# A change to a kernel

A Trainium2 kernel in raw Bass. Each change is traced through the code before it is run; then its result is given, and at the end why.

## The inputs

From the reference program:

~~~python
D_MODEL = 1024
BATCH = 1
SEQ = 2048
DEPTH = 1
DEC_BATCH = 8
DEC_SEQ = 8
PAST_LEN = 4096
PAGE_SIZE = 128
SSM_WIDTH = D_MODEL // 2
SSM_GROUP = 16
N_SSM_GROUPS = SSM_WIDTH // SSM_GROUP
SSM_STATE = 64
ATTN_WIDTH = D_MODEL - SSM_WIDTH
HEAD_DIM = 64
N_HEADS = ATTN_WIDTH // HEAD_DIM
N_KV_HEADS = 2
GQA = N_HEADS // N_KV_HEADS
KV_WIDTH = N_KV_HEADS * HEAD_DIM
IN_WIDTH = SSM_WIDTH + ATTN_WIDTH + 2 * KV_WIDTH
WINDOW = 128
BLOCK = 128
NUM_BUCKETS = 32
MAX_DISTANCE = 128
N_EXPERT_GROUPS = 4
EXPERTS_PER_GROUP = 4
N_EXPERTS = N_EXPERT_GROUPS * EXPERTS_PER_GROUP
TOP_K = 2
D_EXPERT = 256
N_MOD = 6
EPS = 1e-6
NEG_INF = -1e30
kernel_name = "hymba_s5_swa_sink_hmoe_decode_step"
~~~

The reference program's inputs, by name, type and shape:

~~~text
x_prompt: float32 [1, 2048, 1024]
x_sample: float32 [8, 8, 1024]
cache_k: float32 [1, 8, 128, 2, 64]
cache_v: float32 [1, 8, 128, 2, 64]
state_ssm_re: float32 [1, 8, 32, 64]
state_ssm_im: float32 [1, 8, 32, 64]
c_prompt: float32 [1, 1024]
c_sample: float32 [8, 1024]
rel_bias_table: float32 [32, 8]
w_ada: float32 [1, 1024, 6144]
b_ada: float32 [1, 6144]
g_pre_mix: float32 [1, 1024]
g_post_mix: float32 [1, 1024]
g_pre_ffn: float32 [1, 1024]
g_post_ffn: float32 [1, 1024]
w_in: float32 [1, 1024, 1280]
ssm_lam_re: float32 [1, 32, 64]
ssm_lam_im: float32 [1, 32, 64]
ssm_log_dt: float32 [1, 32]
ssm_b_re: float32 [1, 32, 64, 16]
ssm_b_im: float32 [1, 32, 64, 16]
ssm_c_re: float32 [1, 32, 16, 64]
ssm_c_im: float32 [1, 32, 16, 64]
ssm_d: float32 [1, 512]
w_glu: float32 [1, 512, 512]
b_glu: float32 [1, 512]
attn_sinks: float32 [1, 8]
g_ssm_out: float32 [1, 512]
g_attn_out: float32 [1, 512]
w_out: float32 [1, 1024, 1024]
w_group_router: float32 [1, 1024, 4]
b_group_router: float32 [1, 4]
w_expert_router: float32 [1, 1024, 4, 4]
b_expert_router: float32 [1, 4, 4]
w_exp_gate: float32 [1, 16, 1024, 256]
w_exp_up: float32 [1, 16, 1024, 256]
w_exp_down: float32 [1, 16, 256, 1024]
~~~

## The kernel

This version passes the check below. Parts that the changes do not touch are left out, as marked.

~~~python
import math
from contextlib import ExitStack
import numpy as np
import concourse.bass as bass
from concourse import mybir
F32 = mybir.dt.float32
F32R = mybir.dt.float32r
BF16 = mybir.dt.bfloat16
I32 = mybir.dt.int32
U32 = mybir.dt.uint32
ALU = mybir.AluOpType
ACT = mybir.ActivationFunctionType
AX = mybir.AxisListType
P = 128
D = 1024
KD = D // P
SEQ = 2048
# ... lines 18 to 20 left out
NT = NPT + 1
TOK = NT * P
SW = 512
AW = 512
KVW = 128
INW = SW + AW + 2 * KVW
HD = 64
NG, GC, NST = 32, 16, 64
L = 8
NCH = SEQ // L
WIN = 128
NBUCKET = 32
NH, NKV, GQ = 8, 2, 4
NE, EPG, NEG_ = 16, 4, 4
# ... lines 35 to 56 left out
    def sb(self, name, shape, dt=F32):
        return self.stack.enter_context(self.nc.sbuf_tensor(f"{self.tag}_{name}", shape, dt))
    def ps(self, name, shape, dt=F32):
        return self.stack.enter_context(self.nc.psum_tensor(f"{self.tag}_{name}", shape, dt))
    def sem(self, name):
        return self.top.get(f"{self.tag}_{name}")
    def block(self):
        return self.stack.enter_context(self.nc.Block())
class Steps:
    def __init__(self, eng, sem):
        self.eng, self.sem, self.base, self.n = eng, sem, 0, 0
    def then(self, ins):
# ... lines 69 to 76 stand in the diff
    return nc.tensor.matmul(out, lo, w_hi, start=False, stop=final)
class InputWeights:
    def __init__(self, held):
        self.hi, self.lo = held.sb("hi", [P, KD, INW], F32R), held.sb("lo", [P, KD, INW], F32R)
        self.raw = None
        self.even, self.odd, self.rounded, self.rest = (held.sem(n) for n in ("w_even", "w_odd", "rounded", "rest"))
    def load(self, act, T, k):
        arrived = self.odd if k % 2 else self.even
        src, dst = T["w_in"][0, k * P:(k + 1) * P, :], self.raw[:, k % 2, :]
        q_in, q_at = (a[:, SW:SW + AW] for a in (src, dst))
        act.dma_start(dst[:, 0:SW], src[:, 0:SW]).then_inc(arrived, 16)
# ... lines 88 to 90 left out
        act.dma_start(dst[:, SW + AW:], src[:, SW + AW:]).then_inc(arrived, 16)
    def round(self, nc, act, T):
        self.load(act, T, 0)
        self.load(act, T, 1)
        for k in range(KD):
            act.wait_ge(self.odd if k % 2 else self.even, (k // 2 + 1) * 64)
            nc.scalar.activation(self.hi[:, k, :], self.raw[:, k % 2, :], ACT.Copy).then_inc(self.rounded, 1)
# ... lines 98 to 100 left out
    def subtract(self, nc, pool):
        for k in range(KD):
            pool.wait_ge(self.rounded, k + 1)
            nc.gpsimd.tensor_tensor(self.lo[:, k, :], self.raw[:, k % 2, :], self.hi[:, k, :].bitcast(F32), ALU.subtract).then_inc(self.rest, 1)
        pool.wait_ge(self.rest, KD)
def modulation(nc, T, top, win):
    NR = 1 + DB
    NCK = 6 * D // 512
    with Stage(nc, top, "mod") as s:
        c_in, c_act = s.sb("c_in", [NR, D]), s.sb("c_act", [NR, D])
        cT = s.sb("cT", [P, KD, NR])
        ident = s.sb("ident", [P, P])
# ... lines 113 to 121 left out
        folded, stored = s.sem("folded"), s.sem("stored")
# ... lines 123 to 125 left out
        def _(sp):
# ... lines 127 to 134 left out
            for h in range(2):
                for at, j in ((1, 0), (0, 1), (2, 2)):
                    sp.dma_start(T["mods"][:, 3 * h + at, :], mod[:, (3 * h + j) * D:(3 * h + j + 1) * D]).then_inc(stored, 16)
# ... lines 138 to 150 left out
        def _(pe):
            pe.sem_inc(mm_done, 2)
# ... lines 153 to 166 left out
        def _(dve):
            dve.sem_inc(ps_free, 2)
# ... lines 169 to 171 left out
            with dve.Fori(0, NCK // 2) as i:
                for par in range(2):
                    at = bass.ds((i * 2 + par) * 512, 512)
                    dve.wait_ge(mm_done, i * 2 + par + 3)
                    nc.vector.tensor_tensor(mod[:, at], ps_m[0:NR, par, :], mod[:, at], ALU.add).then_inc(mod_done, 1)
                    dve.wait_ge(mod_done, i * 2 + par + 1)
                    dve.sem_inc(ps_free, 1)
# ... lines 179 to 182 left out
def mod_row(T, row, r=0, n=P):
    return T["mods"][r, row, :].partition_broadcast(n)
def load_sample_mod(eng, T, dst, row, arrived):
    for b in range(2 * DB):
        eng.dma_start(dst[b * DT:(b + 1) * DT, :], mod_row(T, row, 1 + b % DB, DT)).then_inc(arrived, 16)
    return 2 * DB * 16
def projection(nc, T, top, win):
    with Stage(nc, top, "pj") as s:
        x, hn = s.sb("x", [P, 2, D]), s.sb("hn", [P, 2, D])
        hi, lo = s.sb("hi", [P, 2, KD, P], F32R), s.sb("lo", [P, 2, KD, P], F32R)
        proj, sq = s.sb("proj", [P, 2, INW]), s.sb("sq", [P, 2, D])
        mod = s.sb("mod", [P, 2, 2, D])
        ident = s.sb("ident", [P, P])
        st = s.sb("st", [P, 2, 4])
# ... lines 197 to 210 left out
        def _(sp):
            def load_x(t, par, arrived):
                sp.wait_ge(x_free, t + 1)
                sp.dma_start(x[:, par, :].unsqueeze(1), xp[:, bass.ds(t, 1), :]).then_inc(arrived, 16)
            def store(t, par, stored):
                sp.wait_ge(out_v, t * 2 + 4)
                sp.wait_ge(out_a, t + 2)
                sp.dma_start(pv[:, bass.ds(t, 1), :], proj[:, par, :].unsqueeze(1)).then_inc(stored, 16)
            sp.sem_inc(st_even, 16)
            sp.sem_inc(st_odd, 16)
# ... lines 221 to 242 left out
        def _(act):
            act.sem_inc(out_a, 1)
            def norm(t, par, arrived, n):
                act.wait_ge(arrived, n)
                nc.scalar.activation(sq[:, par, :], x[:, par, :], ACT.Square, accum_out=st[:, par, 0:1]).then_inc(squared, 1)
                act.wait_ge(meaned, t + 1)
                nc.scalar.activation(st[:, par, 2:3], st[:, par, 1:2], ACT.Sqrt).then_inc(rooted, 1)
            def move(t, par):
                act.wait_ge(t_done, t + 1)
                act.wait_ge(mm_done, t * 3)
                for h in range(2):
                    nc.scalar.activation(hi[:, par, 4 * h:4 * h + 4, :], ps_t[:, h, :].rearrange("p (k n) -> p k n", k=4),
                                         ACT.Copy).then_inc(moved_a, 1)
            def out(t, par, stored, n):
                act.wait_ge(mm_done, t * 3 + 4)
                act.wait_ge(stored, n)
                nc.scalar.activation(proj[:, par, 0:512], ps_m[:, 0, :], ACT.Copy).then_inc(out_a, 1)
# ... lines 260 to 274 left out
        def _(dve):
            dve.sem_inc(x_free, 2)
            dve.sem_inc(out_v, 2)
            def norm(t, par, kind):
                dve.wait_ge(squared, t + 1)
                nc.vector.tensor_scalar(st[:, par, 1:2], st[:, par, 0:1], 1.0 / D, EPS, ALU.mult, ALU.add).then_inc(meaned, 1)
                dve.wait_ge(rooted, t + 1)
                nc.vector.reciprocal(st[:, par, 3:4], st[:, par, 2:3]).then_inc(rstd_ready, 1)
# ... lines 283 to 287 left out
            def move(t, par):
                for h in range(2):
                    part = slice(4 * h, 4 * h + 4)
                    dve.wait_ge(moved_a, t * 2 + h + 1)
                    nc.vector.tensor_tensor(lo[:, par, part, :], ps_t[:, h, :].rearrange("p (k n) -> p k n", k=4),
                                            hi[:, par, part, :].bitcast(F32), ALU.subtract).then_inc(moved_v, 1)
# ... lines 294 to 316 left out
        def _(pe):
            def flip(t, par):
# ... lines 319 to 333 left out
            pe.sem_inc(mm_done, 3)
# ... lines 335 to 341 left out
REC = {}
_at = 0
for _n, _w in (("N", 192), ("T", 128), ("M", 128), ("MS", 128), ("COS", NCH), ("SIN", NCH), ("H0", DB)):
    REC[_n] = (_at, _w)
    _at += _w
RECW = _at + (-_at) % 8
# ... lines 348 to 354 left out
def s5_tables(nc, T, top):
    with Stage(nc, top, "st") as s:
        ident = s.sb("ident", [P, P])
        lam_in = s.sb("lam_in", [NG, 2, 2, NST])
        d_in, d_rep = s.sb("d_in", [NG, GC]), s.sb("d_rep", [NG, L, GC])
        c_in = s.sb("c_in", [P, 2, 4, 2, NST])
        h_in = s.sb("h_in", [P, 2, 2, 2, NST])
        sgn = s.sb("sgn", [P, 1])
        v = s.sb("v", [P, 40, NG])
        vi = s.sb("vi", [P, NG], I32)
        Bm, Cm = s.sb("Bm", [P, 2, NG, GC]), s.sb("Cm", [P, 2, NG, GC])
# ... lines 366 to 378 stand in the diff
        ps_h, ps_n, ps_k = s.ps("ps_h", [P, 2, 2, P]), s.ps("ps_n", [P, 2, 512]), s.ps("ps_k", [P, 2, 512])
        params, bc_in, flipped, sins, mats = s.sem("params"), s.sem("bc_in"), s.sem("flipped"), s.sem("sins"), s.sem("mats")
# ... lines 381 to 389 stand in the diff
        def V(name):
            return v[:, slots.setdefault(name, len(slots)), :]
        rec = T["rec"].rearrange("g q w -> q g w")
# ... lines 393 to 398 stand in the diff
            sp.dma_start(sgn[:, :], T["sgn"]).then_inc(params, 16)
            for h in range(2):
                sp.dma_start(lam_in[:, 0, h, :], T["ssm_lam_re"][0]).then_inc(params, 16)
# ... lines 402 to 404 left out
            for r, name in enumerate(("ssm_c_re", "ssm_c_im")):
# ... lines 406 to 408 left out
            for r, name in enumerate(("state_ssm_re", "state_ssm_im")):
                hv = T[name].rearrange("a (n b) g p -> (b g) (a n) p", n=2)
                for x in range(2):
                    sp.dma_start(h_in[:, :, x, r ^ x, :], hv).then_inc(params, 16)
            sp.wait_ge(kq_out, 8)
# ... lines 414 to 439 stand in the diff
            for r, name in enumerate(("ssm_b_re", "ssm_b_im")):
# ... lines 441 to 462 stand in the diff
            nc.scalar.activation(V("sin1"), V("red1"), ACT.Sin).then_inc(sins, 1)
            nc.scalar.activation(V("cos1"), V("cred1"), ACT.Sin).then_inc(sins, 1)
            nc.scalar.activation(V("sin8"), V("red8"), ACT.Sin).then_inc(sins, 1)
            nc.scalar.activation(V("cos8"), V("cred8"), ACT.Sin).then_inc(sins, 1)
            for g4 in range(8):
# ... lines 468 to 478 stand in the diff
            for r in range(2):
                nc.tensor.transpose(ps_a[:, r * NG:(r + 1) * NG], lam_in[:, r, :, :].rearrange("g h p -> g (h p)"), ident[0:NG, 0:NG])
            pe.wait_ge(d_copied, 1)
# ... lines 482 to 486 left out
                for x in range(2):
                    last = nc.tensor.transpose(ps_h[:, n, x, :], h_in[:, n, x, :, :].rearrange("q h p -> q (h p)"), ident[:, :])
            last.then_inc(flipped, 1)
# ... lines 490 to 496 stand in the diff
                    last = nc.tensor.transpose(ps_n[:, g4 % 2, n * P:(n + 1) * P], NB[:, g, :, :].rearrange("q j c -> q (j c)"), ident[:, :])
                last.then_inc(n_mm, 1)
                for n in range(4):
                    g = g4 * 4 + n
                    last = nc.tensor.matmul(ps_k[0:GC, g4 % 2, n * P:(n + 1) * P], NB[:, g, L - 1, :],
                                            CL[:, g, 0:L, :].rearrange("q t c -> q (t c)"), start=True, stop=True)
                last.then_inc(kq_mm, 1)
        @blk.vector
        def _(dve):
            st_ = Steps(dve, step)
            then = st_.then
            vec = nc.vector
            def ts(out, a, s1, s2, o1, o2):
                then(vec.tensor_scalar(out, a, s1, s2, o1, o2))
            def tt(out, a, b, op):
                then(vec.tensor_tensor(out, a, b, op))
            def stt(out, a, c, b, o1, o2):
                then(vec.scalar_tensor_tensor(out, a, c, b, o1, o2))
            def exp(out, x):
                k, f, p = V("k"), V("f"), V("p")
                ts(k, x, 1.0 / math.log(2.0), MAGIC, ALU.mult, ALU.add)
                ts(k, k, -MAGIC, -126.0, ALU.add, ALU.max)
                ts(k, k, 127.0, None, ALU.min, ALU.bypass)
                stt(f, k, -LN2_HI, x, ALU.mult, ALU.add)
                stt(f, k, -LN2_LO, f, ALU.mult, ALU.add)
                ts(p, f, 1.0 / 5040, 1.0 / 720, ALU.mult, ALU.add)
# ... lines 523 to 525 left out
                ts(k, k, 127.0, float(2 ** 23), ALU.add, ALU.mult)
                then(vec.tensor_copy(vi[:, :], k))
                stt(out, p, 1.0, vi[:, :].bitcast(F32), ALU.add, ALU.mult)
            def reduce_angle(name, a):
                n, r, c = V("k"), V("red" + name), V("cred" + name)
                ts(n, a, 1.0 / TAU, MAGIC, ALU.mult, ALU.add)
                ts(n, n, -MAGIC, None, ALU.add, ALU.bypass)
                stt(r, n, -TAU_1, a, ALU.mult, ALU.add)
                stt(r, n, -TAU_2, r, ALU.mult, ALU.add)
                stt(r, n, -TAU_3, r, ALU.mult, ALU.add)
                ts(r, r, PI_BELOW, -PI_BELOW, ALU.min, ALU.max)
# ... lines 537 to 543 stand in the diff
                then(vec.tensor_tensor(oim, ai, br, ALU.mult))
                then(vec.tensor_tensor(oim, oim, y, ALU.add))
                then(vec.tensor_copy(ore, x))
            dve.wait_ge(params, 16 * 16)
            for j in range(L):
# ... lines 549 to 551 left out
            lr, li, dcol = V("lr"), V("li"), V("dcol")
            then(vec.tensor_copy(lr, ps_a[:, 0:NG]))
            then(vec.tensor_copy(li, ps_a[:, NG:2 * NG]))
            then(vec.tensor_copy(dcol, ps_a[:, 2 * NG:3 * NG]))
            for r in range(2):
                then(vec.tensor_copy(Cm[:, r, :, :].rearrange("q g c -> q (g c)"), ps_c[:, r, :, :].rearrange("q n x -> q (n x)")))
# ... lines 558 to 561 left out
            ar, ai = V("ar"), V("ai")
            tt(ar, lr, V("dt"), ALU.mult)
            tt(ai, li, V("dt"), ALU.mult)
            reduce_angle("1", ai)
            ts(V("ai8"), ai, 8.0, None, ALU.mult, ALU.bypass)
            reduce_angle("8", V("ai8"))
            dve.sem_inc(reduced, 1)
            exp(V("r1"), ar)
            ts(V("ar8"), ar, 8.0, None, ALU.mult, ALU.bypass)
# ... lines 571 to 576 left out
            for m in (1, 2, 4):
                dst, src = slice(m + 1, 2 * m + 1), slice(1, m + 1)
                base = [pw[:, r, m, :].unsqueeze(1).broadcast_to([P, m, NG]) for r in range(2)]
                x, y = (t[:, 0:m * NG].rearrange("p (m g) -> p m g", m=m) for t in (t1, t2))
                cmul(pw[:, 0, dst, :], pw[:, 1, dst, :], pw[:, 0, src, :], pw[:, 1, src, :], base[0], base[1], x, y)
            lo, hi = slice(0, NST), slice(NST, P)
            then(vec.tensor_copy(PP[lo, :, :], pw[lo, 0, :, :]))
# ... lines 584 to 589 stand in the diff
            tt(den, lr, lr, ALU.mult)
            tt(x, li, li, ALU.mult)
            tt(den, den, x, ALU.add)
            then(vec.reciprocal(den, den))
# ... lines 594 to 598 left out
            tt(x, nr, li, ALU.mult)
            tt(fi, fi, x, ALU.subtract)
            tt(fi, fi, den, ALU.mult)
            dve.wait_ge(bc_in, 64)
# ... lines 603 to 623 stand in the diff
                then(vec.memset(E[:, 1, :, 0], 0.0))
                if first is None:
                    then(vec.tensor_copy(E[:, 0, :, 1], V("cos8")))
                    then(vec.tensor_copy(E[:, 1, :, 1], V("sin8")))
                else:
                    cmul(E[:, 0, :, 1], E[:, 1, :, 1], E1[:, 0, :, 8], E1[:, 1, :, 8], E1[:, 0, :, 8], E1[:, 1, :, 8],
                         t1[:, 0:NG], t2[:, 0:NG])
                for m in (0, 1, 2, 4, 8):
                    if m:
                        n = min(m, 15 - m)
                        dst, src = slice(m + 1, m + n + 1), slice(1, n + 1)
                        base = [E[:, r, :, m].unsqueeze(2).broadcast_to([P, NG, n]) for r in range(2)]
                        x, y = (t[:, 0:n * NG].rearrange("p (g m) -> p g m", g=NG) for t in (t1, t2))
                        cmul(E[:, 0, :, dst], E[:, 1, :, dst], E[:, 0, :, src], E[:, 1, :, src], base[0], base[1], x, y)
                    else:
                        n, dst = 1, slice(1, 2)
                        x, y = (t[:, 0:NG].rearrange("p (g m) -> p g m", g=NG) for t in (t1, t2))
                    er, ei = E[:, 0, :, dst], E[:, 1, :, dst]
                    tt(x, er, er, ALU.mult)
                    tt(y, ei, ei, ALU.mult)
                    tt(x, x, y, ALU.add)
# ... lines 645 to 658 stand in the diff
            tt(hpre[:, :, :], h0[:, 0, :, :], pw[:, 0, L, :].unsqueeze(1).broadcast_to(wide), ALU.mult)
            x = t1[:, 0:DB * NG].rearrange("p (b g) -> p b g", b=DB)
# ... lines 661 to 677 stand in the diff
        ident, swap = s.sb("ident", [P, P]), s.sb("swap", [P, P])
        u, us = s.sb("u", [P, 2, L, SW]), s.sb("us", [DB, L, SW])
        y, ys = s.sb("y", [P, 2, L, SW]), s.sb("ys", [DB, L, SW])
        rec = s.sb("rec", [P, U5, RECW])
        ug = s.sb("ug", [P, U5, 3, P])
        uT = s.sb("uT", [P, U5, NCH + DB])
        w1, w2, G = s.sb("w1", [P, 2, NCH]), s.sb("w2", [P, 2, NCH]), s.sb("G", [P, 2, NCH])
        A, B = s.sb("A", [P, 2, NCH + 1]), s.sb("B", [P, 2, NCH + 1])
# ... lines 686 to 692 left out
        rec_in = [s.sem(f"rec{q}") for q in range(U5)]
# ... lines 694 to 696 left out
        last_ready, edges, fin_mm, fin_out, stored = (s.sem(n) for n in ("last_ready", "edges", "fin_mm", "fin_out", "stored"))
# ... lines 698 to 707 left out
        def _(sp):
# ... lines 709 to 714 left out
            with sp.Fori(0, NG // U5) as i:
                for q in range(U5):
                    sp.wait_ge(y_done, i * U5 + q + 1)
                    sp.dma_start(rec[:, q, :].unsqueeze(1), T["rec"].rearrange("g q w -> q g w")[:, bass.ds(i * U5 + q, 1), :]).then_inc(rec_in[q], 16)
# ... lines 719 to 731 left out
        def _(act):
            act.sem_inc(y_out, 1)
            act.wait_ge(loaded, 7 * 16)
            def group(g, q, first=False):
# ... lines 736 to 738 left out
                nc.scalar.activation(ug[:, q, 0:2, :].rearrange("p i (j c) -> p i j c", j=L), u[:, :, :, cols], ACT.Copy).then_inc(ug_ready, 1)
                nc.scalar.activation(ug[0:DB, q, 2, :].rearrange("p (j c) -> p j c", j=L), us[:, :, cols], ACT.Copy).then_inc(ug_ready, 1)
            def out(g, par):
                cols = bass.ds(g * GC, GC)
                act.wait_ge(y_done, g + U5 + 1)
                nc.scalar.activation(y[:, :, :, cols], ps_y[:, par, 0:2 * P].rearrange("p (i j c) -> p i j c", i=2, j=L), ACT.Copy).then_inc(y_a, 1)
                nc.scalar.activation(ys[:, :, cols], ps_y[0:DB, par, 2 * P:3 * P].rearrange("p (j c) -> p j c", j=L), ACT.Copy).then_inc(y_out, 1)
# ... lines 746 to 755 left out
        def _(pe):
            pe.sem_inc(y_done, U5)
            pe.wait_ge(loaded, 7 * 16)
            def flip(g, q, first=False):
# ... lines 760 to 765 left out
            def contribute(g, q, n):
# ... lines 767 to 770 left out
                nc.tensor.matmul(ps_w[:, q % 2, 0:NCH + DB], rec[:, q, a + NST:a + NST + P], uT[:, q, :], start=True, stop=True).then_inc(states, 1)
# ... lines 772 to 778 left out
                    nc.tensor.matmul(ps_y[:, par, c], uT[:, q, c], R(q, "T"), start=True, stop=False)
# ... lines 780 to 782 left out
                nc.tensor.matmul(ps_y[0:DB, par, c], uT[:, q, NCH:NCH + DB], R(q, "T"), start=True, stop=False)
# ... lines 784 to 807 left out
        def _(pool):
            with pool.Fori(0, NG // U5) as i:
                for q in range(U5):
                    g, par = i * U5 + q, q % 2
                    pool.wait_ge(g_ready, g + 1)
                    nc.gpsimd.tensor_tensor(lastB[:, bass.ds(g, 1)], G[:, par, NCH - 1:], R(q, "SIN")[:, NCH - 1:], ALU.mult).then_inc(lastb_ready, 1)
                    nc.gpsimd.tensor_tensor(B[:, par, 1:], G[:, par, :], R(q, "SIN"), ALU.mult).then_inc(b_ready, 1)
        @blk.vector
        def _(dve):
# ... lines 817 to 821 left out
            def turn(g, q, first=False):
# ... lines 823 to 825 left out
                vec.tensor_copy(uT[:, q, :], ps_u[:, :, :].rearrange("p i n -> p (i n)")[:, 0:NCH + DB]).then_inc(uT_ready, 1)
            def scan(g, q):
                par = q % 2
                dve.wait_ge(states, g + 1)
                vec.tensor_tensor(w1[:, par, :], ps_s[:, par, 0:NCH], R(q, "COS"), ALU.mult).then_inc(turned, 1)
                vec.tensor_tensor(w2[:, par, :], ps_w[:, par, 0:NCH], R(q, "SIN"), ALU.mult).then_inc(turned, 1)
                vec.tensor_copy(ss[:, :, bass.ds(g, 1)], ps_s[:, par, NCH:NCH + DB].unsqueeze(2)).then_inc(turned, 1)
# ... lines 833 to 835 left out
                vec.tensor_tensor_scan(G[:, par, :], r8[:, bass.ds(g, 1)].broadcast_to([P, NCH]), w1[:, par, :], 0.0, ALU.mult, ALU.add).then_inc(g_ready, 1)
                dve.wait_ge(g_ready, g + 1)
                vec.tensor_tensor(lastA[:, bass.ds(g, 1)], G[:, par, NCH - 1:], R(q, "COS")[:, NCH - 1:], ALU.mult).then_inc(last_ready, 1)
                vec.tensor_tensor(A[:, par, 1:], G[:, par, :], R(q, "COS"), ALU.mult).then_inc(a_ready, 1)
# ... lines 840 to 859 left out
BW = 3 * WIN
# ... lines 861 to 872 left out
class MixingWeights:
    def __init__(self, held):
        sb = held.sb
        self.w_rt = sb("w_rt", [P, KD, NR])
        self.hi, self.lo = sb("hi", [P, 2 + KD, D], F32R), sb("lo", [P, 2 + KD, D], F32R)
# ... lines 878 to 898 left out
    def split(self, nc, pool, T):
# ... lines 900 to 903 left out
        for k in range(2 + KD):
            pool.wait_ge(self.odd if k % 2 else self.even, (k // 2 + 1) * 16)
            nc.gpsimd.tensor_copy(self.hi[:, k, :], self.raw[:, k % 2, :]).then_inc(self.rounded, 1)
            pool.wait_ge(self.rounded, k + 1)
            nc.gpsimd.tensor_tensor(self.lo[:, k, :], self.raw[:, k % 2, :], self.hi[:, k, :].bitcast(F32), ALU.subtract).then_inc(self.rest, 1)
# ... lines 909 to 913 left out
def attention_bias(nc, T, top, mw):
    with Stage(nc, top, "ab") as s:
        tab, wide, hot = s.sb("tab", [NBUCKET + 1, NH]), s.sb("wide", [NBUCKET + 1, NH, P]), s.sb("hot", [NBUCKET + 1, BW])
        rows = s.sb("rows", [P, NH, BW])
        ps = s.ps("ps", [P, NH, 512])
        loaded, masked, widened, done, moved, stored = (s.sem(n) for n in ("loaded", "masked", "widened", "done", "moved", "stored"))
        blk = s.block()
        @blk.sync
        def _(sp):
# ... lines 923 to 927 left out
            for n, name in enumerate("kv"):
                c0 = SW + AW + n * KVW
# ... lines 930 to 937 left out
        def _(dve):
# ... lines 939 to 941 left out
            nc.vector.tensor_copy(wide[:, :, :], tab[:, :].unsqueeze(2).broadcast_to([NBUCKET + 1, NH, P])).then_inc(widened, 1)
# ... lines 943 to 946 left out
        def _(pe):
            pe.wait_ge(widened, 1)
            for h in range(NH):
                nc.tensor.matmul(ps[:, h, 0:BW], wide[:, h, :], hot[:, :], start=True, stop=True).then_inc(done, 1)
# ... lines 951 to 953 left out
def prompt_attention(nc, T, top, mw):
    with Stage(nc, top, "at") as s:
        ident = s.sb("ident", [P, P])
# ... lines 957 to 976 left out
        def _(sp):
            def load(t, par, arrived):
                sp.dma_start(qk[:, par, :].unsqueeze(1), pv[:, bass.ds(t, 1), 0:AW + KVW]).then_inc(arrived, 16)
            def load_v(t, par):
                sp.dma_start(v[:, par, :].unsqueeze(1), pv[:, bass.ds(t, 1), AW + KVW:]).then_inc(v_odd if par else v_even, 16)
            def store(t, par, stored):
                sp.wait_ge(o_out, t + 2)
                sp.dma_start(av[:, bass.ds(t, 1), :], o[:, par, :].unsqueeze(1)).then_inc(stored, 16)
            sp.sem_inc(st_even, 16)
            sp.sem_inc(st_odd, 16)
# ... lines 987 to 1011 left out
        def _(act):
            def queries(t, par):
                act.wait_ge(flipped, t + 1)
                nc.scalar.activation(kT[:, par, :], ps_t[:, 0, 0:P], ACT.Copy).then_inc(k_moved, 1)
                nc.scalar.activation(qT[:, par, :, :].rearrange("p g n -> p (g n)"), ps_q[:, :], ACT.Copy, scale=HD ** -0.5).then_inc(q_moved, 1)
# ... lines 1017 to 1023 left out
            def probs(t, k0):
                for b in (0, 2):
                    act.wait_ge(turned, t * 4 + b + 1)
                    src = ps_t[:, 0, :].rearrange("p (h k n) -> p h k n", h=2, k=2)
                    nc.scalar.activation(pT[:, 2 * b:2 * b + 2, k0 // WIN:, :], src[:, :, k0 // WIN:, :], ACT.Copy).then_inc(pt_a, 1)
# ... lines 1029 to 1047 left out
        def _(dve):
            vec = nc.vector
            dve.sem_inc(biased, 8)
            dve.sem_inc(o_out, 1)
# ... lines 1052 to 1054 left out
            def maxima(t, par, k0, heads):
                for h in heads:
                    if h % 2 == 0:
                        dve.wait_ge(scored, t * 4 + h // 2 + 1)
                        dve.sem_inc(passed, 1)
                    at = h % 2 * 2 * WIN
# ... lines 1061 to 1068 left out
            def probs(t, k0, b):
                dve.wait_ge(turned, t * 4 + b + 1)
                src = ps_t[:, 1, :].rearrange("p (h k n) -> p h k n", h=2, k=2)
                vec.tensor_copy(pT[:, 2 * b:2 * b + 2, k0 // WIN:, :], src[:, :, k0 // WIN:, :]).then_inc(pt_v, 1)
            def out(t, par, stored, n):
# ... lines 1074 to 1080 left out
                vec.tensor_tensor(o[:, par, :].rearrange("p (h d) -> p h d", h=NH), ps_o[:, :].rearrange("p (h d) -> p h d", h=NH),
                                  rd[:, par, :].unsqueeze(2).broadcast_to([P, NH, HD]), ALU.mult).then_inc(o_out, 1)
# ... lines 1083 to 1098 left out
        def _(pe):
            pe.sem_inc(attended, 1)
            pe.wait_ge(consts, 10 * 16)
            def flip(t, par, arrived, n, first, turned_before=None):
# ... lines 1103 to 1110 left out
            def scores(t, par, blocks, heads=range(NH)):
# ... lines 1112 to 1114 left out
                for h in heads:
# ... lines 1116 to 1119 left out
                    for k in blocks:
                        slot = par if k else 1 - par
                        at = (h % 2 * 2 + k) * WIN
# ... lines 1123 to 1125 left out
            def turn(t, par, blocks, pairs=range(4)):
                for b in pairs:
# ... lines 1128 to 1130 left out
                    for h in (2 * b, 2 * b + 1):
                        for k in blocks:
                            at = (h % 2 * 2 + k) * P
# ... lines 1134 to 1160 left out
            with pe.Fori(0, HALF - 2) as i:
                for par in (1, 0):
                    at = i * 16 + (16 if par else 32)
# ... lines 1164 to 1168 left out
def sample_attention(nc, T, top):
    QKV = AW + 2 * KVW
    NB = 2 * NKV
    KEYS = WIN + DT
    G4 = GQ * DT
    with Stage(nc, top, "as") as s:
        ident = s.sb("ident", [P, P])
# ... lines 1176 to 1184 left out
        (loaded, biases, copied, flipped, moved, scored, step, negated, shifted, exped, turned, pmoved, attended, o_out, stored) = (
            s.sem(n) for n in ("loaded", "biases", "copied", "flipped", "moved", "scored", "step", "negated", "shifted", "exped",
                               "turned", "pmoved", "attended", "o_out", "stored"))
        blk = s.block()
        def store(eng, half):
            for b in range(half * 4, half * 4 + 4):
                for kv in range(NKV):
                    for g in range(GQ):
                        r, row, c = b % 4 * G4 + g * DT, SEQ + b * DT, (kv * GQ + g) * HD
                        eng.dma_start(T["attn"][row:row + DT, c:c + HD], o[r:r + DT, b // 4 * NKV + kv, :]).then_inc(stored, 16)
# ... lines 1195 to 1214 left out
        def _(act):
            act.wait_ge(flipped, 1)
            nc.scalar.activation(qT[:, :, :, :].rearrange("p b g t -> p g b t"), ps_q[:, 0:GQ * NS].rearrange("p (g b t) -> p g b t", g=GQ, b=DB),
                                 ACT.Copy, scale=HD ** -0.5).then_inc(moved, 1)
# ... lines 1219 to 1226 left out
        def _(dve):
            vec = nc.vector
            st_ = Steps(dve, step)
# ... lines 1230 to 1244 left out
            vec.tensor_copy(pc[:, :, :], ps_q[:, :].rearrange("p (n r) -> p n r", n=NB)).then_inc(pmoved, 1)
            vec.tensor_copy(pn[:, :, :], ps_k[0:DT, 0, :].rearrange("p (n r) -> p n r", n=NB)).then_inc(pmoved, 1)
            dve.wait_ge(exped, NB + 1)
# ... lines 1248 to 1253 left out
        def _(pe):
# ... lines 1255 to 1270 left out
            pe.wait_ge(exped, NB)
# ... lines 1272 to 1284 left out
def mixing(nc, T, top, m):
    with Stage(nc, top, "mx") as s:
        ident = s.sb("ident", [P, P])
        w_rt, b_glu, g_s, g_a, mod = m.w_rt, m.b_glu, m.g_s, m.g_a, m.mod
        y, at, x = s.sb("y", [P, 2, SW]), s.sb("at", [P, 2, AW]), s.sb("x", [P, 2, D])
# ... lines 1290 to 1296 left out
        st = s.sb("st", [P, 2, 12])
# ... lines 1298 to 1312 left out
            def sem(self, name):
                return S[f"{name}_{'odd' if self.par else 'even'}"]
        def run(eng, step, pairs=HALF - 1):
# ... lines 1316 to 1327 left out
        def _(sp):
            def load_ya(u, first=False):
                if not first:
                    sp.wait_ge(S["hc_ready"], u.t - 1)
                if u.last:
                    for h in range(2):
                        rows = slice(h * NS, (h + 1) * NS)
                        sp.dma_start(y[rows, u.par, :], T["y"][SEQ:SEQ + NS, :]).then_inc(u.sem("in"), 16)
                        sp.dma_start(at[rows, u.par, :], T["attn"][SEQ:SEQ + NS, :]).then_inc(u.sem("in"), 16)
                else:
                    sp.dma_start(y[:, u.par, :].unsqueeze(1), yv[:, bass.ds(u.t, 1), :]).then_inc(u.sem("in"), 16)
                    sp.dma_start(at[:, u.par, :].unsqueeze(1), av[:, bass.ds(u.t, 1), :]).then_inc(u.sem("in"), 16)
            def load_x(u):
# ... lines 1341 to 1344 left out
                else:
                    sp.dma_start(x[:, u.par, :].unsqueeze(1), xp[:, bass.ds(u.t, 1), :]).then_inc(u.sem("x"), 16)
            def store(u):
                sp.wait_ge(S["hn_ready"], u.t + 1)
                sp.dma_start(x2v[:, bass.ds(u.t, 1), :], x[:, u.par, :].unsqueeze(1)).then_inc(u.sem("stx"), 16)
                sp.dma_start(hnv[:, bass.ds(u.t, 1), :], hn[:, u.par, :].unsqueeze(1)).then_inc(u.sem("sth"), 16)
# ... lines 1351 to 1543 left out
        def _(pe):
            def flip(src, u, flipped):
# ... lines 1546 to 1610 left out
NTILE = (PAIRS + NE * (P - 1)) // P
# ... lines 1612 to 1615 left out
def routing(nc, T, top):
    E16 = [P, NT, NE]
    with Stage(nc, top, "rt") as s:
        lg, bias = s.sb("lg", [P, NT, NR]), s.sb("bias", [P, NR])
        ident, before, ones = s.sb("ident", [P, P]), s.sb("before", [P, P]), s.sb("ones", [P, P])
        valid, dump, tokens, tau = s.sb("valid", [P, NT]), s.sb("dump", [P, 2, NT]), s.sb("tokens", [P, NT]), s.sb("tau", [1, NTILE])
# ... lines 1622 to 1625 left out
        nt, end, base = s.sb("nt", [P, NE]), s.sb("end", [P, NE]), s.sb("base", [P, NE])
# ... lines 1627 to 1632 left out
        (loaded, zeroed, cleared, step, de, exped, hot, counted, slots, scattered, read, turned, tiles_out, stored) = (
            s.sem(n) for n in ("loaded", "zeroed", "cleared", "step", "de", "exped", "hot", "counted", "slots", "scattered",
                               "read", "turned", "tiles_out", "stored"))
# ... lines 1636 to 1678 left out
        def _(dve):
            vec = nc.vector
            st_ = Steps(dve, step)
            tt = lambda o, a, b, op: st_.then(vec.tensor_tensor(o, a, b, op))
            ts = lambda o, a, x, y, p, q: st_.then(vec.tensor_scalar(o, a, x, y, p, q))
# ... lines 1684 to 1687 left out
            mg, gp, m1, m2, e2, den, taken = (f17[n][:, :] for n in ("mg", "gp", "m1", "m2", "e2", "den", "taken"))
# ... lines 1689 to 1715 left out
            for k, oh in enumerate((oh1, oh2)):
                o = OH[:, k, :, :].rearrange("p t (g e) -> p t g e", g=NEG_)
                wide = [P, NT, NEG_, EPG]
# ... lines 1719 to 1759 left out
        ident, tok, plan = s.sb("ident", [P, P]), s.sb("tok", [P, NTILE], U32), s.sb("plan", [1, 3, NTILE], I32)
# ... lines 1761 to 1774 left out
        sem = lambda name, par: S[f"{name}_{'odd' if par else 'even'}"]
# ... lines 1776 to 1829 left out
                act.wait_ge(sem("st", par), q * 16 + 16)
# ... lines 1831 to 1833 left out
                act.dma_start(ov[:, bass.ds(t, 1), :], o[:, par, :].unsqueeze(1)).then_inc(sem("st", par), 16)
# ... lines 1835 to 1869 left out
                dve.wait_ge(sem("st", par), q * 16 + 16)
# ... lines 1871 to 1946 left out
def combine(nc, T, top):
    with Stage(nc, top, "cb") as s:
# ... lines 1949 to 1953 left out
        st, half = s.sb("st", [P, 4]), s.sb("half", [P, 1])
# ... lines 1955 to 1958 left out
        sem = lambda name, par: S[f"{name}_{'odd' if par else 'even'}"]
# ... lines 1960 to 1975 left out
                sp.dma_start(ov[:, bass.ds(t, 1), :], o[:, par, :].unsqueeze(1)).then_inc(sem("st", par), 16)
# ... lines 1977 to 2038 left out
                dve.wait_ge(sem("st", par), q * 16 + 16)
# ... lines 2040 to 2068 left out
        T[name] = nc.dram_tensor(f"scratch_{name}", shape, dt).ap()
# ... lines 2070 to 2101 left out
    arrays, T = {}, {}
# ... lines 2103 to 2105 left out
        T[name] = nc.dram_tensor(f"in_{name}_dram", a.shape, mybir.dt.from_np(a.dtype), kind="ExternalInput").ap()
# ... lines 2107 to 2111 left out
~~~

## The check

Each version is built for the chip and then run in the instruction-level simulator with its race detector on. The run must end, and the outputs must be finite and agree with the reference within bounds. A version can fail by a data race, a semaphore race, a deadlock, NaN or inf, wrong values, a read of memory that it has not written, or a refusal by the build. The simulator fills memory that was never written with NaN and refuses most reads of bytes that still belong to an earlier tile.

## Change 1, to the kernel above

~~~diff
--- before.py
+++ after.py
@@ -69,8 +69,9 @@
         ins.then_inc(self.sem, 1)
         self.n += 1
         self.eng.wait_ge(self.sem, self.base + self.n)
-    def start(self, base):
-        self.base, self.n = base, 0
+    def mark(self, ins):
+        ins.then_inc(self.sem, 1)
+        self.n += 1
 def three_products(nc, out, hi, lo, w_hi, w_lo, first, final):
     nc.tensor.matmul(out, hi, w_hi, start=first, stop=False)
     nc.tensor.matmul(out, hi, w_lo, start=False, stop=False)
@@ -366,13 +367,16 @@
         Bb = s.sb("Bb", [P, 2, NG, GC])
         pw = s.sb("pw", [P, 2, L + 1, NG])
         PP, QQ = s.sb("PP", [P, L + 1, NG]), s.sb("QQ", [P, L + 1, NG])
+        PS, QS = s.sb("PS", [P, L + 1, NG]), s.sb("QS", [P, L + 1, NG])
+        PR, QR = s.sb("PR", [P, L, NG]), s.sb("QR", [P, L, NG])
         t1, t2, t3, t4 = (s.sb(f"t{n}", [P, 2048]) for n in range(1, 5))
         CL, CM = s.sb("CL", [P, NG, L + 1, GC]), s.sb("CM", [P, NG, L, GC])
         NB = s.sb("NB", [P, NG, L, GC])
-        N3, TT = s.sb("N3", [P, NG, 192]), s.sb("TT", [P, NG, P])
+        N3, TT = s.sb("N3", [P, NG, P]), s.sb("TT", [P, NG, P])
         kq = s.sb("kq", [GC, NG, P])
         E1, E16 = s.sb("E1", [P, 2, NG, 16]), s.sb("E16", [P, 2, NG, 16])
-        cosq, sinq = s.sb("cosq", [P, 8, NCH]), s.sb("sinq", [P, 8, NCH])
+        ES = s.sb("ES", [P, 2, NG, 16])
+        phv, php = s.sb("phv", [P, 2, 8, NCH]), s.sb("php", [P, 8, NCH])
         h0, hpre = s.sb("h0", [P, 2, DB, NG]), s.sb("hpre", [P, DB, NG])
         hs = s.sb("hs", [P, NG, DB])
         ps_a, ps_c = s.ps("ps_a", [P, 512]), s.ps("ps_c", [P, 2, 4, P])
@@ -381,9 +385,10 @@
         reduced = s.sem("reduced")
         step, kq_mm, kq_out, kq_moved = s.sem("step"), s.sem("kq_mm"), s.sem("kq_out"), s.sem("kq_moved")
         n_mm, n_out, tables = s.sem("n_mm"), s.sem("n_out"), s.sem("tables")
-        e_ready, cos_ready, sin_ready, pstep = s.sem("e_ready"), s.sem("cos_ready"), s.sem("sin_ready"), s.sem("pstep")
+        e_ready, phv_ready, php_ready, pstep = s.sem("e_ready"), s.sem("phv_ready"), s.sem("php_ready"), s.sem("pstep")
+        powers, cm_ready, even_out, odd_out, php_out = (s.sem(n) for n in ("powers", "cm_ready", "even_out", "odd_out", "php_out"))
         h0_ready, t_ready, hpre_ready = s.sem("h0_ready"), s.sem("t_ready"), s.sem("hpre_ready")
-        cs_even, stored, rec_out = s.sem("cs_even"), s.sem("stored"), s.sem("rec_out")
+        rec_out = s.sem("rec_out")
         tt_zero, d_ready, d_copied = s.sem("tt_zero"), s.sem("d_ready"), s.sem("d_copied")
         blk = s.block()
         slots = {}
@@ -393,6 +398,18 @@
         def rec_cols(name):
             a, w = REC[name]
             return rec[:, :, a:a + w]
+        by_vector = [(name, n) for n in range(3) for name in ("COS", "SIN")]
+        by_pool = [("COS", 3), ("SIN", 3)]
+        def phases(st, eng, name, n, a, b, out, slot_free):
+            gs = slice(n * 8, n * 8 + 8)
+            e16, flip = (E16, 0) if name == "COS" else (ES, 1)
+            hi = [e16[:, r, gs, :].unsqueeze(3).broadcast_to([P, 8, 16, 16]) for r in range(2)]
+            lo = [E1[:, r, gs, :].unsqueeze(2).broadcast_to([P, 8, 16, 16]) for r in range(2)]
+            a4, b4 = (t[:, :].rearrange("p (g a b) -> p g a b", g=8, a=16) for t in (a, b))
+            st.mark(eng.tensor_tensor(a4, hi[0], lo[flip], ALU.mult))
+            st.then(eng.tensor_tensor(b4, hi[1], lo[1 - flip], ALU.mult))
+            slot_free()
+            return eng.tensor_tensor(out.rearrange("p g n -> p (g n)"), a[:, :], b[:, :], ALU.add if flip else ALU.subtract)
         @blk.sync
         def _(sp):
             sp.dma_start(ident[:, :], T["ident"]).then_inc(params, 16)
@@ -414,26 +431,25 @@
             sp.wait_ge(tt_zero, 1)
             for j in range(L):
                 sp.dma_start(TT[j * GC:(j + 1) * GC, :, j * GC:], kq[:, :, 0:P - j * GC]).then_inc(kq_moved, 16)
-            sp.wait_ge(n_out, 16)
-            sp.dma_start(rec_cols("N"), N3[:, :, :]).then_inc(rec_out, 16)
-            sp.wait_ge(t_ready, 1)
-            sp.dma_start(rec_cols("T"), TT[:, :, :]).then_inc(rec_out, 16)
+            sp.wait_ge(n_out, 8)
+            at = REC["N"][0]
+            sp.dma_start(rec[:, :, at:at + P], N3[:, :, :]).then_inc(rec_out, 16)
+            sp.dma_start(rec[:, :, at + P:at + P + NST], N3[:, :, 0:NST]).then_inc(rec_out, 16)
             sp.dma_start(rec_cols("M"), CL[:, :, 1:, :].rearrange("q g t c -> q g (t c)")).then_inc(rec_out, 16)
+            sp.wait_ge(cm_ready, 2)
             sp.dma_start(rec_cols("MS"), CM[:, :, :, :].rearrange("q g t c -> q g (t c)")).then_inc(rec_out, 16)
             sp.wait_ge(hpre_ready, 2)
             sp.dma_start(rec_cols("H0"), hs[:, :, :]).then_inc(rec_out, 16)
             sp.dma_start(T["r8"], V("r8")).then_inc(rec_out, 16)
             sp.dma_start(T["hpre"], hpre[:, :, :].rearrange("q b g -> q (b g)")).then_inc(rec_out, 16)
-            a, b = REC["COS"][0], REC["SIN"][0]
-            for n in range(4):
-                gs = slice(n * 8, n * 8 + 8)
-                sp.wait_ge(cos_ready, n + 1)
-                sp.dma_start(rec[:, gs, a:a + NCH], cosq[:, :, :]).then_inc(cs_even, 16)
-                sp.wait_ge(sin_ready, n + 1)
-                sp.dma_start(rec[:, gs, b:b + NCH], sinq[:, :, :]).then_inc(stored, 16)
-            sp.wait_ge(cs_even, 64)
-            sp.wait_ge(stored, 64)
-            sp.wait_ge(rec_out, 7 * 16)
+            sp.wait_ge(t_ready, 1)
+            sp.dma_start(rec_cols("T"), TT[:, :, :]).then_inc(rec_out, 16)
+            for u, (name, n) in enumerate(by_vector):
+                sp.wait_ge(phv_ready, u + 1)
+                sp.dma_start(rec_cols(name)[:, n * 8:n * 8 + 8, :], phv[:, u % 2, :, :]).then_inc(odd_out if u % 2 else even_out, 16)
+            sp.wait_ge(even_out, 3 * 16)
+            sp.wait_ge(odd_out, 3 * 16)
+            sp.wait_ge(rec_out, 8 * 16)
         @blk.gpsimd
         def _(pool):
             nc.gpsimd.memset(TT[:, :, :], 0.0).then_inc(tt_zero, 1)
@@ -441,22 +457,22 @@
                 bv = T[name].rearrange("a g p c -> p (a g) c")
                 for h in range(2):
                     pool.dma_start(Bm[h * NST:(h + 1) * NST, r, :, :], bv).then_inc(bc_in, 16)
+            st_ = Steps(pool, pstep)
+            pool.wait_ge(powers, 1)
+            for tau in (1, 1 + L // 2):
+                wide = [P, NG, L // 2, GC]
+                x, y = (t[:, :].rearrange("p (g t c) -> p g t c", g=NG, t=L // 2) for t in (t3, t4))
+                p, q = (a[:, tau:tau + L // 2, :].rearrange("p t g -> p g t").unsqueeze(3).broadcast_to(wide) for a in (PP, QQ))
+                c0, c1 = (Cm[:, r, :, :].unsqueeze(2).broadcast_to(wide) for r in range(2))
+                st_.mark(nc.gpsimd.tensor_tensor(x, c0, q, ALU.mult))
+                st_.then(nc.gpsimd.tensor_tensor(y, c1, p, ALU.mult))
+                nc.gpsimd.tensor_tensor(CM[:, :, tau - 1:tau - 1 + L // 2, :], x, y, ALU.subtract).then_inc(cm_ready, 1)
+                pool.wait_ge(cm_ready, 1 if tau == 1 else 2)
             pool.wait_ge(e_ready, 1)
-            st_ = Steps(pool, pstep)
-            for n in range(4):
-                gs = slice(n * 8, n * 8 + 8)
-                hi = [E16[:, r, gs, :].unsqueeze(3).broadcast_to([P, 8, 16, 16]) for r in range(2)]
-                lo = [E1[:, r, gs, :].unsqueeze(2).broadcast_to([P, 8, 16, 16]) for r in range(2)]
-                a, b = (t[:, :].rearrange("p (g a b) -> p g a b", g=8, a=16) for t in (t3, t4))
-                if n:
-                    pool.wait_ge(sin_ready, n)
-                st_.then(nc.gpsimd.tensor_tensor(a, hi[0], lo[1], ALU.mult))
-                st_.then(nc.gpsimd.tensor_tensor(b, hi[1], lo[0], ALU.mult))
-                st_.then(nc.gpsimd.tensor_tensor(t3[:, :], t3[:, :], t4[:, :], ALU.add))
-                if n:
-                    pool.wait_ge(stored, n * 16)
-                nc.gpsimd.tensor_scalar(sinq[:, :, :].rearrange("p g n -> p (g n)"), t3[:, :], sgn[:, 0:1], None,
-                                        ALU.mult).then_inc(sin_ready, 1)
+            for u, (name, n) in enumerate(by_pool):
+                phases(st_, nc.gpsimd, name, n, t3, t4, php[:, :, :],
+                       lambda: pool.wait_ge(php_out, 16) if u else None).then_inc(php_ready, 1)
+                pool.wait_ge(php_ready, u + 1)
         @blk.scalar
         def _(act):
             act.wait_ge(reduced, 1)
@@ -468,11 +484,14 @@
                 act.wait_ge(n_mm, g4 + 1)
                 src = ps_n[:, g4 % 2, :].rearrange("p (g n) -> p g n", g=4)
                 gs = slice(g4 * 4, g4 * 4 + 4)
-                nc.scalar.activation(N3[:, gs, 0:P], src, ACT.Copy).then_inc(n_out, 1)
-                nc.scalar.activation(N3[:, gs, P:P + NST], src[:, :, 0:NST], ACT.Copy).then_inc(n_out, 1)
+                nc.scalar.activation(N3[:, gs, :], src, ACT.Copy).then_inc(n_out, 1)
                 act.wait_ge(kq_mm, g4 + 1)
                 nc.scalar.activation(kq[:, gs, :], ps_k[0:GC, g4 % 2, :].rearrange("p (g n) -> p g n", g=4),
                                      ACT.Copy).then_inc(kq_out, 1)
+            for u, (name, n) in enumerate(by_pool):
+                act.wait_ge(php_ready, u + 1)
+                act.dma_start(rec_cols(name)[:, n * 8:n * 8 + 8, :], php[:, :, :]).then_inc(php_out, 16)
+            act.wait_ge(php_out, 2 * 16)
         @blk.tensor
         def _(pe):
             pe.wait_ge(params, 16 * 16)
@@ -490,7 +509,7 @@
             pe.wait_ge(mats, 1)
             for g4 in range(8):
                 if g4 >= 2:
-                    pe.wait_ge(n_out, 2 * (g4 - 1))
+                    pe.wait_ge(n_out, g4 - 1)
                     pe.wait_ge(kq_out, g4 - 1)
                 for n in range(4):
                     g = g4 * 4 + n
@@ -537,7 +556,7 @@
                 stt(c, r, -1.0, r, ALU.mult, ALU.max)
                 ts(c, c, -1.0, math.pi / 2, ALU.mult, ALU.add)
             def cmul(ore, oim, ar, ai, br, bi, x, y):
-                then(vec.tensor_tensor(x, ar, br, ALU.mult))
+                st_.mark(vec.tensor_tensor(x, ar, br, ALU.mult))
                 then(vec.tensor_tensor(y, ai, bi, ALU.mult))
                 then(vec.tensor_tensor(x, x, y, ALU.subtract))
                 then(vec.tensor_tensor(y, ar, bi, ALU.mult))
@@ -584,6 +603,12 @@
             then(vec.tensor_copy(PP[hi, :, :], pw[hi, 1, :, :]))
             ts(QQ[lo, :, :], pw[lo, 1, :, :], -1.0, None, ALU.mult, ALU.bypass)
             then(vec.tensor_copy(QQ[hi, :, :], pw[hi, 0, :, :]))
+            dve.sem_inc(powers, 1)
+            st_.mark(vec.tensor_scalar(PS[:, :, :], PP[:, :, :], sgn[:, 0:1], None, ALU.mult))
+            st_.mark(vec.tensor_scalar(QS[:, :, :], QQ[:, :, :], sgn[:, 0:1], None, ALU.mult))
+            for j in range(L):
+                st_.mark(vec.tensor_copy(PR[:, j, :], PP[:, L - 1 - j, :]))
+                st_.mark(vec.tensor_copy(QR[:, j, :], QQ[:, L - 1 - j, :]))
             nr, den, fr, fi, x = V("nr"), V("den"), V("fr"), V("fi"), V("x")
             ts(nr, pw[:, 0, 1, :], -1.0, None, ALU.add, ALU.bypass)
             ni = pw[:, 1, 1, :]
@@ -603,21 +628,20 @@
             wide = [P, NG, GC]
             x, y = (t[:, 0:NG * GC].rearrange("p (g c) -> p g c", g=NG) for t in (t1, t2))
             cmul(Bb[:, 0], Bb[:, 1], Bm[:, 0], Bm[:, 1], fr.unsqueeze(2).broadcast_to(wide), fi.unsqueeze(2).broadcast_to(wide), x, y)
-            for j in range(L):
-                p7, q7 = (a[:, L - 1 - j, :].unsqueeze(2).broadcast_to(wide) for a in (PP, QQ))
-                tt(x, Bb[:, 0], p7, ALU.mult)
-                tt(y, Bb[:, 1], q7, ALU.mult)
-                tt(NB[:, :, j, :], x, y, ALU.add)
-            for tau in range(L + 1):
-                pt, qt = (a[:, tau, :].unsqueeze(2).broadcast_to(wide) for a in (PP, QQ))
-                tt(x, Cm[:, 0], pt, ALU.mult)
-                tt(y, Cm[:, 1], qt, ALU.mult)
-                tt(x, x, y, ALU.add)
-                ts(CL[:, :, tau, :], x, sgn[:, 0:1], None, ALU.mult, ALU.bypass)
-                if tau:
-                    tt(x, Cm[:, 0], qt, ALU.mult)
-                    tt(y, Cm[:, 1], pt, ALU.mult)
-                    tt(CM[:, :, tau - 1, :], x, y, ALU.subtract)
+            def powers_times(out, m0, m1, p, q, n):
+                wide = [P, NG, n, GC]
+                x, y = (t[:, 0:NG * n * GC].rearrange("p (g t c) -> p g t c", g=NG, t=n) for t in (t1, t2))
+                p, q = (a.rearrange("p t g -> p g t").unsqueeze(3).broadcast_to(wide) for a in (p, q))
+                st_.mark(vec.tensor_tensor(x, m0.unsqueeze(2).broadcast_to(wide), p, ALU.mult))
+                then(vec.tensor_tensor(y, m1.unsqueeze(2).broadcast_to(wide), q, ALU.mult))
+                tt(out, x, y, ALU.add)
+            HL = L // 2
+            for j in (0, HL):
+                js = slice(j, j + HL)
+                powers_times(NB[:, :, js, :], Bb[:, 0], Bb[:, 1], PR[:, js, :], QR[:, js, :], HL)
+            for tau, n in ((0, HL), (HL, HL), (L, 1)):
+                ts_ = slice(tau, tau + n)
+                powers_times(CL[:, :, ts_, :], Cm[:, 0], Cm[:, 1], PS[:, ts_, :], QS[:, ts_, :], n)
             dve.sem_inc(mats, 1)
             for E, first in ((E1, None), (E16, E1)):
                 then(vec.memset(E[:, 0, :, 0], 1.0))
@@ -645,14 +669,16 @@
                     ts(x, x, -0.5, 1.5, ALU.mult, ALU.add)
                     tt(er, er, x, ALU.mult)
                     tt(ei, ei, x, ALU.mult)
+            ts(ES[:, :, :, :].rearrange("q r g a -> q (r g a)"), E16[:, :, :, :].rearrange("q r g a -> q (r g a)"), sgn[:, 0:1], None, ALU.mult, ALU.bypass)
             dve.sem_inc(e_ready, 1)
-            dve.wait_ge(kq_moved, 8 * 16)
-            for n in range(4):
-                gs = slice(n * 8, n * 8 + 8)
-                x = t1[:, 0:1024].rearrange("p (g n) -> p g n", g=8)
-                tt(x, ident[:, :].unsqueeze(1).broadcast_to([P, 8, P]), dcol[:, gs].unsqueeze(2).broadcast_to([P, 8, P]), ALU.mult)
-                tt(TT[:, gs, :], TT[:, gs, :], x, ALU.add)
-            dve.sem_inc(t_ready, 1)
+            def skip():
+                dve.wait_ge(kq_moved, 8 * 16)
+                for n in range(4):
+                    gs = slice(n * 8, n * 8 + 8)
+                    x = t1[:, 0:1024].rearrange("p (g n) -> p g n", g=8)
+                    tt(x, ident[:, :].unsqueeze(1).broadcast_to([P, 8, P]), dcol[:, gs].unsqueeze(2).broadcast_to([P, 8, P]), ALU.mult)
+                    tt(TT[:, gs, :], TT[:, gs, :], x, ALU.add)
+                dve.sem_inc(t_ready, 1)
             wide = [P, DB, NG]
             then(vec.tensor_copy(hs[:, :, :], h0[:, 0, :, :].rearrange("q b g -> q g b")))
             ts(V("si"), pw[:, 1, L, :], sgn[:, 0:1], -1.0, ALU.mult, ALU.mult)
@@ -661,17 +687,12 @@
             tt(x, h0[:, 1, :, :], V("si").unsqueeze(1).broadcast_to(wide), ALU.mult)
             tt(hpre[:, :, :], hpre[:, :, :], x, ALU.add)
             dve.sem_inc(hpre_ready, 2)
-            for n in range(4):
-                gs = slice(n * 8, n * 8 + 8)
-                hi_ = [E16[:, r, gs, :].unsqueeze(3).broadcast_to([P, 8, 16, 16]) for r in range(2)]
-                lo_ = [E1[:, r, gs, :].unsqueeze(2).broadcast_to([P, 8, 16, 16]) for r in range(2)]
-                a, b = (t[:, :].rearrange("p (g a b) -> p g a b", g=8, a=16) for t in (t1, t2))
-                tt(a, hi_[0], lo_[0], ALU.mult)
-                tt(b, hi_[1], lo_[1], ALU.mult)
-                if n:
-                    dve.wait_ge(cs_even, n * 16)
-                nc.vector.tensor_tensor(cosq[:, :, :].rearrange("p g n -> p (g n)"), t1[:, :], t2[:, :], ALU.subtract).then_inc(cos_ready, 1)
-                dve.wait_ge(cos_ready, n + 1)
+            for u, (name, n) in enumerate(by_vector):
+                if u == 4:
+                    skip()
+                phases(st_, vec, name, n, t1, t2, phv[:, u % 2, :, :],
+                       lambda: dve.wait_ge(odd_out if u % 2 else even_out, u // 2 * 16) if u >= 2 else None).then_inc(phv_ready, 1)
+                dve.wait_ge(phv_ready, u + 1)
 U5 = 4
 def s5(nc, T, top):
     with Stage(nc, top, "s5") as s:
~~~

### Trace

1. The hunks, in order.
 - `Steps`: `start` goes; `mark` arrives (increment without a wait).
 - Buffers: `PS`, `QS`, `PR`, `QR`, `ES`, `phv`, `php` are added; `N3` shrinks from 192 to 128 columns; `cosq` and `sinq` go.
 - Semaphores: `phv_ready`, `php_ready`, `powers`, `cm_ready`, `even_out`, `odd_out`, `php_out` arrive; `cos_ready`, `sin_ready`, `cs_even`, `stored` go.
 - `by_vector` (6 units), `by_pool` (2 units) and the helper `phases` are added.
 - SP: N is stored in two DMAs, MS waits on `cm_ready`, T moves behind H0, and a loop stores the `phv` slots.
 - Pool: computes `CM` through `t3`/`t4`, then two phase units into `php`.
 - ACT: one `N3` copy per `g4`, then two stores of `php`.
 - PE: its `n_out` wait becomes `g4 - 1`.
 - DVE: `cmul` uses `mark`; `powers` is signalled; sign and reversal tables are made; `NB` and `CL` come in halves; `ES` is made; the TT update moves into `skip()`; the phase loop has two slots.

2. Does `mark` leave a read unguarded? In `cmul`, `st_.mark(vec.tensor_tensor(x, ar, br, ALU.mult))` adds 1 to `n`, and the next `then` adds 1 and waits for `base + n`. With n = 10 before, the wait is for 12, which needs both increments. The second product does not touch `x`, and the subtract that reads both comes after the wait. The 18 marks after `powers` (2 + 16) read `PP`, `QQ`, `sgn`; the next `ts(nr, ...)` waits for all of them. `PS` and `PR` are first read much later. Closed by `self.eng.wait_ge(self.sem, self.base + self.n)`.

3. Space, in bytes per partition for the printed tensors.
 - `ident` to `vi`: 512 + 1024 + 64 + 512 + 4096 + 2048 + 4 + 5120 + 128 = 13508.
 - `Bm`, `Cm`, `Bb` 12288; `pw` 2304; `PP`, `QQ` 2304; the four new power tables 1152·2 + 1024·2 = 4352.
 - `t1`–`t4` 32768; `CL` 18432; `CM`, `NB`, `N3`, `TT`, `kq` 5·16384 = 81920.
 - `E1`, `E16` 8192; `ES` 4096; `phv` 16384; `php` 8192; `h0`, `hpre`, `hs` 4096, taking DB = 8.
 - Total 208836. The Trainium skill's SBUF page gives about 208 KiB usable, so about 4,000 bytes remain. What else may be allocated outside this stage is not printed; nothing printed shows an overflow.

4. Pool's `CM`. `pool.wait_ge(powers, 1)` is met by `dve.sem_inc(powers, 1)`, which follows the waited copy into `QQ[hi]`; `PP` and `Cm` were written through `then` before it. Does DVE use `t3` or `t4` at that time? The printed DVE lines use `t1` and `t2` only. Shapes: [128, 32, 4, 16] has 2048 elements, the size of `t3`. Half 1 writes tau−1 = 0..3, half 2 writes 4..7, with p and q at tau 1..4 and 5..8. The value is c0·QQ − c1·PP, as before. Reuse of `t3` by the second half waits for `cm_ready` at 1. All operands are in SBUF, so the skill's ban on GpSimd in PSUM is not met. Closed.

5. `N3`. ACT now increments `n_out` once per `g4`, 8 in all; SP waits for 8. PE at g4 = 2 waits for 1, which frees slot 0, and at g4 = 7 waits for 6. Columns 128..191 of the record repeat columns 0..63, matching the old second copy. `rec_out` now counts N twice, M, MS, H0, r8, hpre, T: 8 DMAs, and the final wait is 8·16. The counts agree.

6. `NB` and `CL`. `PR[j]` = `PP[L-1-j]`, so `NB[:, :, j, :]` keeps Bb0·PP[7−j] + Bb1·QQ[7−j]. `CL` takes `PS`, `QS`, which carry `sgn`; the groups (0,4), (4,4), (8,1) cover tau 0..8. `M` is stored after `n_out` reaches 8, and those transposes follow `mats`, which follows `CL`. Values and order hold.

7. `phases` values. COS: E16re·E1re − E16im·E1im. SIN: ES0·E1im + ES1·E1re, with `ES` = sgn·`E16`; this equals the old scaled sum. The `ts` making `ES` waits before `dve.sem_inc(e_ready, 1)`. Pool's second unit waits for `php_out` at 16 before overwriting `php`, and ACT stores it after `php_ready` 1. That pair has no cycle: ACT's store needs only Pool's unit 0.

8. The `phv` ring. DVE, for u = 0..5, writes slot u % 2; for u >= 2, `slot_free` runs `dve.wait_ge(odd_out if u % 2 else even_out, u // 2 * 16)`.
 - u = 0: no slot wait; slot 0 is written, `phv_ready` = 1.
 - u = 1: no slot wait; slot 1 is written, `phv_ready` = 2.
 - u = 2: both products run, then DVE waits for `even_out` >= 16.
 - u = 4 would first call `skip()`, then need `even_out` >= 32; u = 5 would need `odd_out` >= 32.
 Who raises `even_out` to 16? Only SP's store of u = 0 in `for u, (name, n) in enumerate(by_vector)`.

9. Can SP reach that store? SP's order after hpre is `sp.wait_ge(t_ready, 1)`, then the T store, then the loop over `by_vector`. The printed increment of `t_ready` is `dve.sem_inc(t_ready, 1)` inside `skip()`. Is `skip()` called anywhere else? The definition `def skip():` only defines it, where the old code ran those lines inline before the phases. Its one call is under `if u == 4:`.
 So SP needs `t_ready` = 1 to issue the u = 0 store; `t_ready` needs DVE to reach u = 4; DVE is held in u = 2 until `even_out` is 16; `even_out` needs SP's u = 0 store. The cycle has no other entry: the old inline `t_ready` increment is deleted, and ACT and Pool touch only `php_out` and `php_ready`.

10. Does anything before this point already stop? SP reaches the `t_ready` wait: `n_out` 8 comes from ACT, `cm_ready` 2 from Pool, `hpre_ready` 2 from DVE before its phase loop. `kq_moved` is filled by SP's earlier eight DMAs, so `skip()` itself would not have blocked. The eight `kq_out` increments do not depend on `t_ready`. Everything leading in completes, and both queues then wait for ever.

11. Weighing. No earlier race or illegal operand was found; the space margin of about 4,000 bytes leaves a small doubt. The wait cycle between SP at `sp.wait_ge(t_ready, 1)` and DVE at u = 2 on `even_out` holds on every schedule, because each queue runs its waits in program order. The forecast is a deadlock in the tables stage.

Verdict before the run: it deadlocks (chance of passing: 2 in 100).

### Result

The version deadlocked.

~~~text
DeadlockException: Deadlock detected!
simulate(): machine quiescent with 8 timeline(s) still parked — deadlock:
  Core 0: SP waits for DVE, DVE waits for SP.
  The program has branches, so an instruction said to be still to come may never run.
  Core 0: SP is stuck at I-971 (DMACopy, kernel.py:446): st_t_ready (Sem157) is 0 and must be >= 1. DVE I-1761 (EventSemaphore, just before kernel.py:409) would add 1, but comes 14 instructions after I-1736, where DVE is stuck.
  Core 0: DVE is stuck at I-1736 (TensorTensor, kernel.py:412): st_even_out (Sem153) is 0 and must be >= 16. SP I-973 (DMACopy, kernel.py:449) would add 16, but comes 1 instruction after I-971, where SP is stuck; 2 more instructions would add to it.
  Core 0: PE is stuck at I-1782 (EventSemaphore, just after kernel.py:520): barrier_Pool_Activation_PE_DVE_SP_release (Sem97) is 0 and must be >= 1. PL I-1789 (EventSemaphore) would add 4, but comes 1 instruction after I-1788, where PL is stuck; 14 more instructions would add to it.
  Core 0: PL is stuck at I-1788 (EventSemaphore, just after kernel.py:412): barrier_Pool_Activation_PE_DVE_SP_gather (Sem96) is 2 and must be >= 4. ACT I-2443 (Drain, just after kernel.py:766) would add 1, but comes 63 instructions after I-1780, where ACT is stuck; 57 more instructions would add to it.
  Core 0: ACT is stuck at I-1780 (EventSemaphore, just before kernel.py:760): barrier_Pool_Activation_PE_DVE_SP_releas
~~~

## Trying a fix

Step 9 of the trace found this: SP at I-971 sees `st_t_ready` 0, needing 1; DVE at I-1736 sees `st_even_out` 0, needing 16. `skip()` must precede DVE's first slot wait, at u = 2; moving its call there leaves SP's order of stores alone.

~~~diff
--- before.py
+++ after.py
@@ -689,5 +689,5 @@
             dve.sem_inc(hpre_ready, 2)
             for u, (name, n) in enumerate(by_vector):
-                if u == 4:
+                if u == 2:
                     skip()
                 phases(st_, vec, name, n, t1, t2, phv[:, u % 2, :, :],
~~~

With the call at u = 2, `t_ready` rises before any wait on `even_out`, and `skip()` needs only `kq_moved`, raised by SP before its T wait. Unit 1's add has been awaited through `phv_ready`, so `t1` is free. Counts and space stay the same, and later slot waits follow stores that SP can reach. What remains is a fault in the phase stores or values that the deadlock hid; the traced formulas make that unlikely. Chance of passing: 93 in 100.

The patched version passed the check.

The pass confirms the cure: DVE raises `t_ready` before its first slot wait. The try's "must precede" is too strong, since moving SP's T wait and store behind its first two `phv` stores would also break the cycle. The patch adds no wait but gives up part of the deferral: the TT update and its `kq_moved` wait now precede units 2 and 3. The patched version was not run on a chip.

## Why change 1 failed

The rule comes from the code and the message: each queue meets its waits in program order, so an increment placed behind a wait cannot help to meet that wait. Before the change, the inline TT update raised `t_ready` ahead of every phase unit of DVE, so SP's T wait never depended on a phase store. The hang guide in the Trainium skill lists an unsatisfiable set of semaphore waits as a cause of kernel hangs, so a chip would hang too (not run).

The trace in hindsight. Steps 8 and 9 decided it. Step 9's clause that ACT and Pool touch only `php_out` and `php_ready` is too narrow, since they also raise `n_out`, `kq_out` and `cm_ready`; no printed line of theirs raises `t_ready` or `even_out`, so its conclusion stands.

Recounted: step 3's parts sum to 208836, leaving about 4,000 bytes of about 208 KiB. `rec_out` collects 8 increments of 16: N twice, M, MS, H0, r8, hpre, T. `n_out` reaches 8.

Step 3 rested on DB = 8 and unprinted allocations outside the stage; the run shows that the build found space. Step 4 judged DVE's use of `t3` and `t4` by the printed lines, and some DVE lines are left out; the copy that writes `Cm` is printed. SP being stuck at `t_ready` confirms step 10: the `n_out`, `cm_ready` and `hpre_ready` waits were passed. The pass of the patched version supports the value checks in steps 4, 6 and 7 for the simulator. The trace named no second fault, and none showed.

To carry over. When work that raises a semaphore is moved into a later trip of a ring-buffered loop, check that the draining queue does not wait for that semaphore ahead of a store whose completion the producing queue waits for before it reaches the moved work.
